# A change to a kernel

A Trainium2 kernel in Tile for eight cores. Each change is traced through the code before it is run; then its result is given, and at the end why.

## The inputs

From the reference program:

~~~python
D_MODEL = 1024
BATCH = 1
SEQ = 256
DEPTH = 2
MEM_LEN = 256
N_EVEN = (DEPTH + 1) // 2
N_ODD = DEPTH // 2
EPS = 1e-6
NEG_BIG = -1e30
TINY = 1e-30
HGRN_HEADS = 4
HGRN_DK = 128
HGRN_DV = 128
HGRN_WIDTH = HGRN_HEADS * HGRN_DK
HGRN_CHUNK = 64
CONV_CH = D_MODEL - HGRN_WIDTH
CONV_WIDTH = 31
EVEN_IN = 4 * HGRN_WIDTH + 2 * CONV_CH
DA_HEADS = 8
DA_HEAD_DIM = 64
DA_VDIM = 2 * DA_HEAD_DIM
ODD_IN = 3 * DA_HEADS * 2 * DA_HEAD_DIM
Q_BLOCK = 128
REL_BUCKETS = 32
REL_MAX_DIST = 128
XA_HEADS = 4
XA_HEAD_DIM = D_MODEL // XA_HEADS
N_GROUPS = 4
EXPERTS_PER_GROUP = 4
N_EXPERTS = N_GROUPS * EXPERTS_PER_GROUP
TOP_K = 2
EXPERT_FF = 512
kernel_name = "hybrid_hgrn2_conv_diffattn_hmoe"
_drawn_inputs = setup_float32
def setup_float32(seed: int = 0) -> dict:
    key = jax.random.key(0)
    ks = iter(jax.random.split(key, 40))
    nrm = lambda shape, scale: jax.random.normal(next(ks), shape, jnp.float32) * scale
    gain = lambda shape: 1.0 + nrm(shape, 0.05)
    D = D_MODEL
    return {
        "x": nrm((BATCH, SEQ, D), 1.0),
        "mem": nrm((BATCH, MEM_LEN, D), 1.0),
        "rel_bias": nrm((REL_BUCKETS, DA_HEADS), 0.5),
        "mem_norm_g": gain((D,)),
        "final_norm_g": gain((D,)),
        "hgrn_lb": nrm((N_EVEN, HGRN_WIDTH), 0.5),
        "norm_mix_g": gain((DEPTH, D)),
        "norm_xattn_g": gain((DEPTH, D)),
        "norm_ffn_g": gain((DEPTH, D)),
        "even_w_in": nrm((N_EVEN, D, EVEN_IN), D ** -0.5),
        "even_w_out": nrm((N_EVEN, HGRN_HEADS * HGRN_DV + CONV_CH, D), (HGRN_HEADS * HGRN_DV + CONV_CH) ** -0.5),
        "hgrn_norm_g": gain((N_EVEN, HGRN_DV)),
        "conv_dw": nrm((N_EVEN, CONV_WIDTH, CONV_CH), CONV_WIDTH ** -0.5),
        "conv_db": nrm((N_EVEN, CONV_CH), 0.02),
        "conv_ln_g": gain((N_EVEN, CONV_CH)),
        "conv_ln_b": nrm((N_EVEN, CONV_CH), 0.02),
        "odd_w_qkv": nrm((N_ODD, D, ODD_IN), D ** -0.5),
        "odd_w_out": nrm((N_ODD, DA_HEADS * DA_VDIM, D), (DA_HEADS * DA_VDIM) ** -0.5),
        "lam_q1": nrm((N_ODD, DA_HEAD_DIM), 0.1),
        "lam_k1": nrm((N_ODD, DA_HEAD_DIM), 0.1),
        "lam_q2": nrm((N_ODD, DA_HEAD_DIM), 0.1),
        "lam_k2": nrm((N_ODD, DA_HEAD_DIM), 0.1),
        "subln_g": gain((N_ODD, DA_VDIM)),
        "xa_wq": nrm((DEPTH, D, D), D ** -0.5),
        "xa_wkv": nrm((DEPTH, D, 2 * D), D ** -0.5),
        "xa_wo": nrm((DEPTH, D, D), D ** -0.5),
        "moe_w_grp": nrm((DEPTH, D, N_GROUPS), D ** -0.5),
        "moe_b_grp": nrm((DEPTH, N_GROUPS), 0.01),
        "moe_w_exp": nrm((DEPTH, D, N_EXPERTS), D ** -0.5),
        "moe_b_exp": nrm((DEPTH, N_EXPERTS), 0.01),
        "moe_w1": nrm((DEPTH, N_EXPERTS, D, EXPERT_FF), D ** -0.5),
        "moe_w3": nrm((DEPTH, N_EXPERTS, D, EXPERT_FF), D ** -0.5),
        "moe_w2": nrm((DEPTH, N_EXPERTS, EXPERT_FF, D), EXPERT_FF ** -0.5),
    }
def setup_float32(seed=0):
    import zlib
    import numpy as np
    out = dict(_drawn_inputs(seed))
    spreads = {}
    factors = {'moe_b_grp': 3.312, 'moe_b_exp': 8.0}
    for name, (base, spread) in spreads.items():
        noise = np.random.default_rng([zlib.crc32(name.encode()), seed]).standard_normal(out[name].shape)
        drawn = base * np.exp(spread * noise) if base else spread * noise
        out[name] = __import__('jax').numpy.asarray(drawn.astype(out[name].dtype))
    for name, factor in factors.items():
        out[name] = (out[name] * factor).astype(out[name].dtype)
    return out
def setup_inputs():
    return {k: jnp.asarray(v).astype(jnp.bfloat16) for k, v in setup_float32(0).items()}
~~~

## The kernel

This version passes the check below. Parts that the changes do not touch are left out, as marked.

~~~python
import math
import ml_dtypes
import numpy as np
import concourse.bass as bass
from concourse import mybir
BF = mybir.dt.bfloat16
F32 = mybir.dt.float32
A = mybir.AluOpType
AF = mybir.ActivationFunctionType
X = mybir.AxisListType.X
G8 = [list(range(8))]
EPS = 1e-6
LN_EXP = "natural_log_exp_and_others"
def input_shard_spec():
    return {
        "moe_w1": (None, ("core_a", "core_b", "hbm"), None, None),
        "moe_w3": (None, ("core_a", "core_b", "hbm"), None, None),
        "moe_w2": (None, ("core_a", "core_b", "hbm"), None, None),
    }
def _hgrn_masks():
    s = np.arange(128)[:, None]
    t = np.arange(128)[None, :]
    ms = [s == t]
    for l in range(7):
        b = 1 << l
        ms.append((s // (2 * b) == t // (2 * b)) & (s % (2 * b) < b) & (t % (2 * b) >= b))
    return np.stack(ms, 1).astype(ml_dtypes.bfloat16)
# ... lines 28 to 42 left out
def kernel(tc, ins, outs):
    nc = tc.nc
    V, S, P, T, Q = nc.vector, nc.scalar, nc.gpsimd, nc.tensor, nc.sync
# ... lines 46 to 50 left out
    with ExitStack() as es:
        cp = es.enter_context(tc.sbuf_pool(name="const", bufs=1))
        wp = es.enter_context(tc.sbuf_pool(name="weights", bufs=1))
        sp = es.enter_context(tc.sbuf_pool(name="work", bufs=1))
        pp = es.enter_context(tc.psum_pool(name="ps", bufs=8))
        def ps(dt=F32):
            return pp.tile([128, 512 if dt == F32 else 1024], dt, tag="ps", name="ps")
        def act(out, in_, func, scale=1.0, bias=None, accum=None):
            kw = {}
            if bias is not None:
                kw["bias"] = bias
            if accum is not None:
                kw["accum_out"] = accum
            return S.activation(out, in_, func, scale=scale, **kw)
        def bc(ap, axis, n):
            a = ap.unsqueeze(axis)
            shp = list(a.shape)
            shp[axis] = n
            return a.broadcast_to(shp)
        def exchange(dst, src, *, gather=False):
            with tc.collective(replica_groups=G8, shared_outs=[dst], sems=1) as cc:
                if gather:
                    inc = cc.remote_dma_broadcast_einops(dst, src, remote_sem=cc.sems[0], repeat="R p f -> S p R f")
                else:
                    inc = cc.remote_dma_broadcast_einops(dst, src, remote_sem=cc.sems[0], rearrange="R p S f -> S p R f")
                cc.wait_inc(cc.sems[0], inc, acquire=[dst])
# ... lines 77 to 82 left out
        ones = cp.tile([128, 128], BF, name="ones")
        V.memset(ones[:], 1.0)
        warm = cp.tile([128, 512], BF, name="warm")
        V.memset(warm[:], 0.0)
        def warm_pe(n):
            p_ = ps()
            while n > 0:
                w_ = 512 if n >= 1 else 256
                T.matmul(p_[:, 0:w_], lhsT=ones[:], rhs=warm[:, 0:w_], start=True, stop=True)
                n -= 1
        eps = cp.tile([128, 1], F32, name="eps")
        V.memset(eps[:], EPS)
        one = cp.tile([128, 1], F32, name="one")
        V.memset(one[:], 1.0)
        def gate(dma, inst):
            if inst is not None:
                tc.add_manual_dep(dma.ins, inst.ins.name,
                                  mybir.DependencyInfo(mybir.DependencyClass.Sync, mybir.DependencyReason.DATA),
                                  reason="paced load")
        queue = []
        smalls = []
        def small(out, in_):
            smalls.append(lambda: Q.dma_start(out=out, in_=in_))
        n_late = 0
        def pump(nbytes, after=None, late=True):
            while queue and nbytes > 0:
                n, fn = queue.pop(0)
                gate(fn(), after)
                nbytes -= n
                if smalls and (late or len(smalls) > n_late):
                    gate(smalls.pop(0)(), after)
        def load(tile_ap, src, nbytes):
            queue.append((nbytes, lambda: Q.dma_start(out=tile_ap, in_=src)))
        flip_d = nc.inline_tensor(np.eye(128, dtype=np.float32)[::-1].astype(ml_dtypes.bfloat16), name="c_flip")
        flip = cp.tile([128, 128], BF, name="flip")
        ident = cp.tile([128, 128], BF, name="ident")
        vec = cp.tile([128, 128], BF, name="vec")
# ... lines 120 to 122 left out
        def vrow(eng, name, ap, n):
            nonlocal r
            eng.dma_start(out=vec[r:r + n, :], in_=ap)
            rows[name] = r
            r += n
        xf = sp.tile([128, 2, 1024], BF, tag="mr", name="xf")
        w_in = wp.tile([128, 8, 6, 128], BF, tag="w_in", name="w_in")
        win_v = ins["even_w_in"][0].rearrange("(k p) n -> p k n", p=128)
        def load_win(j):
            Q.dma_start(out=w_in[:, :, j, :], in_=win_v[:, :, bass.ds(grp * 128 + 512 * j, 128)])
# ... lines 133 to 141 left out
        memt = sp.tile([128, 2, 1024], BF, tag="mp", name="memt")
# ... lines 143 to 147 left out
        hm = cp.tile([128, 1], F32, name="hm")
        Q.dma_start(out=hm[:], in_=hm_d[bass.ds(pid, 1), :].rearrange("a p -> p a"))
        masks = cp.tile([128, 8, 128], BF, name="masks")
        Q.dma_start(out=masks[:], in_=masks_d[:, :, :])
        load_win(3)
        xl = sp.tile([32, 1024], BF, tag="xl", name="xl")
        for hf in range(2):
            small(xl[16 * hf:16 * hf + 16, :], ins["x"][0, bass.ds(pid * 16 + 128 * hf, 16), :])
        vec2 = cp.tile([128, 128], BF, name="vec2")
# ... lines 157 to 168 left out
        for l in range(2):
            if l == 0:
                n_early = len(smalls)
            w = wp.tile([128, 8, 20], BF, name=f"wr{l}")
# ... lines 173 to 175 left out
            b_ = cp.tile([32, 20], BF, name=f"rb{l}")
# ... lines 177 to 179 left out
        tb = cp.tile([33, 1], BF, name="tb")
        V.memset(tb[:], -1e30)
        small(tb[0:32, :], ins["rel_bias"][:, bass.ds(pid, 1)])
        oh = sp.tile([33, 512], BF, tag="m_oh", name="oh")
        small(oh[:], oh_d[:, :])
        lamv = cp.tile([128, 4, 64], BF, name="lamv")
# ... lines 186 to 190 left out
        for l in range(2):
            w = wp.tile([128, 8, 2, 128], BF, name=f"wkv{l}")
# ... lines 193 to 196 left out
        def load_big(name, ap, tag):
            w = wp.tile([128, 8, 1024], BF, tag=tag, name=name)
            v_ = ap.rearrange("(k p) n -> p k n", p=128)
            for c in range(8):
                load(w[:, c, :], v_[:, c, :], 262144)
            return w
        def load_moe(l):
            res = {}
            for e in range(2):
                for nm in ("moe_w1", "moe_w3"):
                    res[nm, e] = wp.tile([128, 8, 512], BF, tag=f"{nm}_{e}", name=f"{nm}_{l}_{e}")
                w2 = res["moe_w2", e] = wp.tile([128, 4, 1024], BF, tag=f"w2_{e}", name=f"moe_w2_{l}_{e}")
                v2 = ins["moe_w2"][l, e].rearrange("(k p) n -> p k n", p=128)
                for fp in range(2):
                    for nm in ("moe_w1", "moe_w3"):
                        v_ = ins[nm][l, e].rearrange("(k p) n -> p k n", p=128)
                        for c in range(2):
                            load(res[nm, e][:, 4 * c:4 * c + 4, 256 * fp:256 * fp + 256],
                                 v_[:, 4 * c:4 * c + 4, 256 * fp:256 * fp + 256], 262144)
                    for f in (2 * fp, 2 * fp + 1):
                        load(w2[:, f, :], v2[:, f, :], 262144)
            return res
# ... lines 219 to 225 left out
        moe0 = load_moe(0)
# ... lines 227 to 230 left out
        vt = cp.tile([128, 256], F32, name="vt")
        V.tensor_copy(vt[:, 0:128], pv[:, 0:128])
        warm_pe(3)
        def vcol(name, n=1, off=0):
            return vt[:, rows[name] + off:rows[name] + off + n]
        def row_rstd(ssum, n, shape, tag, scale_n=None):
            l_ = sp.tile(shape, F32, tag=tag + "l", name="lnv")
            act(l_[:], ssum, AF.Ln, scale=1.0 / n, bias=eps[0:shape[0], :])
            r_ = sp.tile(shape, F32, tag=tag + "r", name="rstd")
            act(r_[:], l_[:], AF.Exp, scale=-0.5)
            return r_
        def norm_transpose(src, gcols, dst, both, scr):
            ss = sp.tile([128, 2], F32, tag="nt_ss", name="ss", bufs=2)
            rs = [None, None]
            junk_t = sp.tile([128, 1024], BF, tag="gd", name="junk")
            for t in (1, 0):
# ... lines 247 to 250 left out
                else:
                    act(junk[:], src[:, t, :], AF.Square, accum=ss[:, t:t + 1])
                if not both:
                    rs[t] = row_rstd(ss[:, t:t + 1], 1024, [128, 1], f"nt{t}")[:]
            yield
            if both:
                r_ = row_rstd(ss[:], 1024, [128, 2], "ntm")
                rs = [r_[:, 0:1], r_[:, 1:2]]
            pts, xns = {}, {}
            def scale_t(t):
                xn = xns[t] = sp.tile([128, 1024], BF, tag=scr[t], name="xn")
                (P if both else V).tensor_scalar(out=xn[:], in0=src[:, t, :], scalar1=rs[t], scalar2=None, op0=A.mult)
            def tr(t):
                pt = pts[t] = ps(BF)
                for k in range(8):
                    T.transpose(pt[:, 128 * k:128 * k + 128], xns[t][:, 128 * k:128 * k + 128], ident[:])
            def evac_v(t):
                V.tensor_tensor(out=dst[:, :, 128 * t:128 * t + 128],
                                in0=pts[t][:].rearrange("p (k t) -> p k t", k=8),
                                in1=bc(gcols, 2, 128), op=A.mult)
            if both:
                scale_t(1)
# ... lines 273 to 278 left out
                for k in range(8):
                    act(dst[:, k, 0:128], pts[0][:, 128 * k:128 * k + 128], AF.Copy, scale=gcols[:, k:k + 1])
                yield
                return
            scale_t(1)
            tr(1)
            warm_pe(3)
            scale_t(0)
            tr(0)
            warm_pe(5)
            evac_v(1)
            V.tensor_tensor(out=dst[:, 0:5, 0:128], in0=pts[0][:, 0:640].rearrange("p (k t) -> p k t", k=5),
                            in1=bc(gcols[:, 0:5], 2, 128), op=A.mult)
            for k in range(5, 8):
                act(dst[:, k, 0:128], pts[0][:, 128 * k:128 * k + 128], AF.Copy, scale=gcols[:, k:k + 1])
            yield
        diag = wp.tile([128, 31, 128], BF, tag="diag", name="diag")
        dve_taps = []
        for w_ in range(31):
            if w_ % 3 == 0:
                dve_taps.append(w_)
            else:
                P.tensor_scalar(out=diag[:, w_, :], in0=ident[:], scalar1=vcol("dw", 1, w_), scalar2=None, op0=A.mult)
        def dve_diag(n):
            for _ in range(min(n, len(dve_taps))):
                w_ = dve_taps.pop(0)
                V.tensor_scalar(out=diag[:, w_, :], in0=ident[:], scalar1=vcol("dw", 1, w_), scalar2=None, op0=A.mult)
        dve_diag(5)
        hT = sp.tile([128, 8, 256], BF, tag="ha", name="hT")
        nx = norm_transpose(xf, vcol("mix", 8), hT, False, ("t4", "nt_xn"))
        next(nx)
        S.preload_act_table_set("sigmoid_and_others")
        next(nx)
        dve_diag(20)
        memT = sp.tile([128, 8, 256], BF, name="memT")
        nm = norm_transpose(memt, vcol("mem", 8), memT, True, ("t4", "nt_xn"))
        next(nm)
        def proj(j, sl, n):
            p_ = ps()
            for k in range(8):
                T.matmul(p_[:, 0:n], lhsT=w_in[:, k, j, :], rhs=hT[:, k, sl], start=(k == 0), stop=(k == 7))
            return p_
        p_zf = proj(1, slice(0, 256), 256)
        fz = sp.tile([128, 2, 128], F32, tag="or1r", name="fz")
        Z = sp.tile([128, 3, 128], F32, tag="or1l", name="Z")
        act(fz[:].rearrange("p a b -> p (a b)"), p_zf[:, 0:256], AF.Sigmoid)
        act(Z[:, 0:2, :].rearrange("p a b -> p (a b)"), p_zf[:, 0:256], AF.Sigmoid, scale=-1.0)
        V.tensor_scalar(out=fz[:], in0=fz[:], scalar1=1e-30, scalar2=None, op0=A.max)
        p_zq = proj(0, slice(128, 256), 128)
        sq_ = sp.tile([128, 128], F32, name="sgq")
        act(sq_[:], p_zq[:, 0:128], AF.Sigmoid)
        zb0 = sp.tile([128, 2, 128], BF, name="zb0")
        qf = sp.tile([128, 128], F32, name="qf")
        V.tensor_tensor(out=qf[:], in0=sq_[:], in1=p_zq[:, 0:128], op=A.mult)
        V.tensor_copy(zb0[:, 1, :], qf[:])
        V.tensor_tensor(out=Z[:, 2, :], in0=qf[:], in1=fz[:, 1, :], op=A.mult)
        vtok = sp.tile([128, 2, 128], BF, name="vtok")
        sgg = sp.tile([128, 128], F32, name="sgg")
        scv = sp.tile([128, 158], F32, name="scv")
        ub = sp.tile([128, 158], BF, name="ub")
        pay = sp.tile([128, 8, 4, 16], BF, name="pay")
        def split(hi, lo, f):
            act(hi, f, AF.Copy)
            return V.tensor_tensor(out=lo, in0=f, in1=hi, op=A.subtract)
        def mem_kv(l):
            if l:
                kvp = sp.tile([128, 512], BF, tag="xl", name="kvp1")
            else:
                kvp = (sp.tile([128, 256], BF, tag="gp", name="kp0"), sp.tile([128, 256], BF, tag="m_oh0", name="vp0"))
# ... lines 348 to 355 left out
        kvr = [(sp.tile([128, 8, 256], BF, name="kr0"), sp.tile([128, 8, 256], BF, name="vr0")), wp.tile([128, 8, 512], BF, tag="w_in", name="kvr1")]
        def kt_of(l, c):
            return kvr[0][0][:, c, :] if l == 0 else kvr[1][:, c, 0:256]
        def v_of(l, c, m):
            if l == 0:
                return kvr[0][1][:, c, 128 * m:128 * m + 128]
            return kvr[1][:, c, 256 + 128 * m:384 + 128 * m]
        pr_ = {}
        def bg0():
            p_zi = pr_["zi"] = ps()
            for t in range(2):
                for k in range(8):
                    T.matmul(p_zi[:, 128 * t:128 * t + 128], lhsT=hT[:, k, 128 * t:128 * t + 128], rhs=w_in[:, k, 2, :],
                             start=(k == 0), stop=(k == 7))
        def bg1():
            pr_["cv"] = proj(5, slice(98, 256), 158)
            V.tensor_copy(vtok[:].rearrange("p a b -> p (a b)"), pr_["zi"][:, 0:256])
        def bg2():
            pr_["cu"] = proj(4, slice(98, 256), 158)
            act(scv[:], pr_["cv"][:, 0:158], AF.Sigmoid)
        def bg3():
            S.preload_act_table_set(LN_EXP)
            pr_["zg"] = proj(3, slice(128, 256), 128)
        def conv(lo, hi):
            for w_ in range(lo, hi):
                T.matmul(pr_["c"][:, 0:128], lhsT=diag[:, w_, :], rhs=ub[:, w_:w_ + 128], start=(w_ == 0), stop=(w_ == 30))
        def bg4():
            pr_["c"] = ps()
            V.tensor_tensor(out=ub[:], in0=scv[:], in1=pr_["cu"][:, 0:158], op=A.mult)
            V.tensor_scalar(out=ub[:, 0:30], in0=ub[:, 0:30], scalar1=hm[:], scalar2=None, op0=A.mult)
            conv(0, 16)
            next(nm)
            V.tensor_scalar(out=sgg[:], in0=pr_["zg"][:, 0:128], scalar1=-80.0, scalar2=None, op0=A.max)
        def bg5():
            conv(16, 31)
            act(sgg[:], sgg[:], AF.Exp, scale=-1.0)
        def bg6():
            act(sgg[:], sgg[:], AF.Ln, bias=one[:])
            cf = sp.tile([128, 8, 16], F32, name="cf")
            V.tensor_scalar(out=cf[:].rearrange("p s i -> p (s i)"), in0=pr_["c"][:, 0:128],
                            scalar1=vcol("db"), scalar2=None, op0=A.add)
            V.tensor_copy(pay[:, :, 2, :], cf[:])
            V.tensor_tensor(out=pay[:, :, 3, :], in0=cf[:], in1=pay[:, :, 2, :], op=A.subtract)
            pr_["cf"] = cf
# ... lines 400 to 402 left out
        def gram(i, kk, qq):
            T.matmul(grams[i // 4][:, 128 * (i % 4):128 * (i % 4) + 128], lhsT=kk, rhs=qq, start=True, stop=True)
        kb0 = sp.tile([128, 128], BF, name="kb0")
        act(kb0[:], Z[:, 1, :], AF.Copy)
        gram(0, kb0[:], zb0[:, 1, :])
        mg = sp.tile([128, 8, 128], BF, tag="gd", name="mg")
        def mask_grams(b):
            V.tensor_tensor(out=mg[:, 4 * b:4 * b + 4, :], in0=grams[b][:].rearrange("p (a t) -> p a t", a=4),
                            in1=masks[:, 4 * b:4 * b + 4, :], op=A.mult)
        tot = fz
        zb = None
        for l in range(7):
            B = 1 << l
            nb2 = 64 // B
            zb = sp.tile([128, 2, 128], BF, tag="zb", name="zb", bufs=3)
            if l in (3, 4):
                P.tensor_copy(zb[:], Z[:, 1:3, :])
            else:
                act(zb[:], Z[:, 1:3, :], AF.Copy)
            gram(1 + l, zb[:, 0, :], zb[:, 1, :])
            tv = tot[:].rearrange("p a (n two) -> p a n two", two=2)
            qv = Z[:, 2, :].rearrange("p (n two b) -> p n two b", two=2, b=B)[:, :, 1, :]
            if l < 6:
                nt = sp.tile([128, 2, nb2], F32, name=f"tot{l}")
                V.tensor_tensor(out=nt[:], in0=tv[:, :, :, 0], in1=tv[:, :, :, 1], op=A.mult)
            V.tensor_tensor(out=qv, in0=qv, in1=bc(tv[:, 1, :, 0], 2, B), op=A.mult)
            kv = Z[:, 0:2, :].rearrange("p a (n two b) -> p a n two b", two=2, b=B)[:, :, :, 0, :]
            V.tensor_tensor(out=kv, in0=kv, in1=bc(tv[:, :, :, 1], 3, B), op=A.mult)
            if l == 5:
                mask_grams(0)
# ... lines 433 to 436 left out
        zo = sp.tile([128, 2, 128], BF, name="zo")
        act(zo[:, 1, :], Z[:, 2, :], AF.Copy)
        act(zo[:, 0, :], Z[:, 0, :], AF.Copy, scale=hm[:])
        p_go = ps()
        T.matmul(p_go[:, 0:128], lhsT=zo[:, 0, :], rhs=zo[:, 1, :], start=True, stop=True)
        mask_grams(1)
        go = sp.tile([128, 128], BF, name="go")
        act(go[:], p_go[:, 0:128], AF.Copy)
        p_o = ps()
        for i in range(8):
            T.matmul(p_o[:, 0:128], lhsT=vtok[:, 1, :], rhs=mg[:, i, :], start=(i == 0), stop=False)
        T.matmul(p_o[:, 0:128], lhsT=vtok[:, 0, :], rhs=go[:], start=False, stop=True)
        bgs[6]()
        osq = sp.tile([128, 128], BF, tag="m_h1", name="osq", bufs=2)
        act(osq[:], p_o[:, 0:128], AF.Square)
        p_os = ps()
        T.matmul(p_os[:, 0:128], lhsT=ones[:], rhs=osq[:], start=True, stop=True)
        next(nm)
        lno = sp.tile([128, 128], F32, tag="lno", name="lno")
        act(lno[:], p_os[:, 0:128], AF.Ln, scale=1.0 / 128, bias=eps[:])
        V.scalar_tensor_tensor(out=lno[:], in0=lno[:], scalar=0.5, in1=sgg[:], op0=A.mult, op1=A.add)
        orstd = sp.tile([128, 128], F32, tag="orstd", name="orstd")
        act(orstd[:], lno[:], AF.Exp, scale=-1.0)
        V.scalar_tensor_tensor(out=orstd[:], in0=p_o[:, 0:128], scalar=vcol("hg"), in1=orstd[:], op0=A.mult, op1=A.mult)
        V.tensor_copy(pay[:, :, 0, :], orstd[:].rearrange("p (s i) -> p s i", s=8))
        pay_done = V.tensor_tensor(out=pay[:, :, 1, :], in0=orstd[:].rearrange("p (s i) -> p s i", s=8),
                                   in1=pay[:, :, 0, :], op=A.subtract)
        rt = sp.tile([128, 8, 64], BF, name="rt")
        exchange(rt[:], pay[:].rearrange("p s a i -> p s (a i)"))
        next(nm)
        pump(5 << 18, pay_done, False)
        pxl = ps(BF)
        for k in range(8):
            T.transpose(pxl[:, 32 * k:32 * k + 32], xl[:, 128 * k:128 * k + 128], ident[0:32, 0:32])
        x0 = sp.tile([128, 8, 32], F32, tag="xres", name="x0", bufs=3)
        V.tensor_copy(x0[:], pxl[:, 0:256].rearrange("p (k t) -> p k t", k=8))
        pv2 = ps(BF)
        T.transpose(pv2[:, 0:128], vec2[:], ident[:])
        V.tensor_copy(vt[:, 128:256], pv2[:, 0:128])
        rtv = rt[:].rearrange("p (g h) (a i) -> p g h a i", h=2, a=4)
        cat = sp.tile([128, 8, 2, 32], BF, tag="cat", name="cat")
        for j_ in range(2):
            P.tensor_copy(cat[:, 0:4, j_, :].rearrange("p g (h i) -> p g h i", h=2), rtv[:, :, :, j_, :])
        cr = sp.tile([128, 4, 32], F32, name="cr")
        V.tensor_tensor(out=cr[:].rearrange("p g (h i) -> p g h i", h=2), in0=rtv[:, :, :, 2, :], in1=rtv[:, :, :, 3, :], op=A.add)
        crb = sp.tile([128, 4, 32], BF, name="crb")
        V.tensor_copy(crb[:].rearrange("p g (h i) -> p g h i", h=2), rtv[:, :, :, 2, :])
        csq = sp.tile([128, 4, 32], BF, name="csq")
        V.tensor_tensor(out=csq[:], in0=cr[:], in1=cr[:], op=A.mult)
        p_st = ps()
        for g in range(4):
            T.matmul(p_st[:, 0:32], lhsT=ones[:], rhs=crb[:, g, :], start=(g == 0), stop=(g == 3))
        for g in range(4):
            T.matmul(p_st[:, 32:64], lhsT=ones[:], rhs=csq[:, g, :], start=(g == 0), stop=(g == 3))
        kv0 = mem_kv(0)
        st = sp.tile([128, 2, 32], F32, name="st")
        V.tensor_scalar(out=st[:].rearrange("p a b -> p (a b)"), in0=p_st[:, 0:64], scalar1=1.0 / 512, scalar2=None, op0=A.mult)
        mu2 = sp.tile([128, 32], F32, name="mu2")
        V.tensor_tensor(out=mu2[:], in0=st[:, 0, :], in1=st[:, 0, :], op=A.mult)
        V.tensor_tensor(out=mu2[:], in0=st[:, 1, :], in1=mu2[:], op=A.subtract)
        V.tensor_scalar(out=mu2[:], in0=mu2[:], scalar1=0.0, scalar2=None, op0=A.max)
        crs = row_rstd(mu2[:], 1, [128, 32], "cr")
        cn = sp.tile([128, 4, 32], F32, name="cn")
        V.tensor_tensor(out=cn[:], in0=cr[:], in1=bc(st[:, 0, :], 1, 4), op=A.subtract)
        V.tensor_tensor(out=cn[:], in0=cn[:], in1=bc(vcol("lng", 4), 2, 32), op=A.mult)
        V.tensor_tensor(out=cn[:], in0=cn[:], in1=bc(crs[:], 1, 4), op=A.mult)
        V.tensor_tensor(out=cn[:], in0=cn[:], in1=bc(vcol("lnb", 4), 2, 32), op=A.add)
        S.preload_act_table_set("silu_and_others")
        ce = sp.tile([128, 4, 32], F32, name="ce")
        act(ce[:], cn[:], AF.Silu)
        kv_i = act(kv0[0][0][:], kv0[1][:, 0:256], AF.Copy)
        exchange(kvr[0][0][:], kv0[0][0][:], gather=True)
        pump(5 << 18, kv_i, False)
        V.tensor_copy(cat[:, 4:8, 0, :], ce[:])
        V.tensor_tensor(out=cat[:, 4:8, 1, :], in0=ce[:], in1=cat[:, 4:8, 0, :], op=A.subtract)
        S.preload_act_table_set(LN_EXP)
        def linear(w, rhs, fill=()):
            p_ = ps()
            for k in range(8):
                for m in range(8):
                    T.matmul(p_[:, 32 * m:32 * m + 32], lhsT=w[:, k, 128 * m:128 * m + 128], rhs=rhs[:, k, :],
                             start=(k == 0 and m == 0), stop=(k == 7), skip_group_check=True)
                if k in fill:
                    warm_pe(1)
            return p_
        def linear2(w, rhs):
            p_ = ps()
            for k in range(8):
                for m in range(8):
                    T.matmul(p_[:, 64 * m:64 * m + 64], lhsT=w[:, k, 128 * m:128 * m + 128],
                             rhs=rhs[:, k, :, :].rearrange("p a t -> p (a t)"), start=(k == 0 and m == 0),
                             stop=(k == 7), skip_group_check=True)
            return p_[:].rearrange("p (k a t) -> p k a t", k=8, a=2)
        def residual2(x_, pv_, nm):
            y = sp.tile([128, 8, 32], F32, tag="xres", name=nm, bufs=3)
            V.tensor_tensor(out=y[:], in0=x_[:], in1=pv_[:, :, 0, :], op=A.add)
            V.tensor_tensor(out=y[:], in0=y[:], in1=pv_[:, :, 1, :], op=A.add)
            return y
        def v3(p_):
            return p_[:, 0:256].rearrange("p (k t) -> p k t", k=8)
        res_i = [None]
        def residual(x_, p_, nm):
            y = sp.tile([128, 8, 32], F32, tag="xres", name=nm, bufs=3)
            res_i[0] = V.tensor_tensor(out=y[:], in0=x_[:], in1=v3(p_), op=A.add)
            return y
        def stats(x_, want_sq=False):
            s_ = sp.tile([128, 8, 32], BF, tag="st_sq", name="s_", bufs=2)
            act(s_[:], x_[:], AF.Square)
            p_ = ps()
            for k in range(8):
                T.matmul(p_[:, 0:32], lhsT=ones[:], rhs=s_[:, k, :], start=(k == 0), stop=(k == 7))
            r_ = row_rstd(p_[:, 0:32], 1024, [128, 32], "tok")
            return (r_, s_) if want_sq else r_
        def gained(x_, gname, l, dt=BF):
            y = sp.tile([128, 8, 32], dt, tag="xg" if dt == BF else "xgf", name="xg")
            V.tensor_tensor(out=y[:], in0=x_[:], in1=bc(vcol(gname, 8, 8 * l), 2, 32), op=A.mult)
            return y
        def cross_attn(x_, l, wq, wo):
            rs = stats(x_)
            if l == 0:
                v_i = act(kv0[0][1][:], kv0[1][:, 256:512], AF.Copy)
                exchange(kvr[0][1][:], kv0[0][1][:], gather=True)
                pump(7 << 18, v_i)
            xg = gained(x_, "xat", l)
            pq = linear(wq, xg)
            warm_pe(2)
            qT = sp.tile([128, 8, 32], BF, tag="qT", name="qT")
            V.scalar_tensor_tensor(out=qT[:], in0=v3(pq), scalar=1.0 / 16, in1=bc(rs[:], 1, 8), op0=A.mult, op1=A.mult)
            sc = ps()
            for h in range(4):
                for d in range(2):
                    T.matmul(sc[32 * h:32 * h + 32, 0:256], lhsT=qT[:, 2 * h + d, :], rhs=kt_of(l, 2 * h + d),
                             start=(d == 0), stop=(d == 1), tile_position=(0, 32 * h))
            warm_pe(5)
            mx = sp.tile([128, 1], F32, tag="xa_mx", name="mx")
            V.tensor_reduce(out=mx[:], in_=sc[:, 0:256], axis=X, op=A.max, negate=True)
            pr = sp.tile([128, 256], BF, tag="xa_p", name="pr")
            sm = sp.tile([128, 1], F32, tag="xa_s", name="sm")
            act(pr[:], sc[:, 0:256], AF.Exp, bias=mx[:], accum=sm[:])
            V.reciprocal(out=sm[:], in_=sm[:])
            V.tensor_scalar(out=pr[:], in0=pr[:], scalar1=sm[:], scalar2=None, op0=A.mult)
            pt = ps(BF)
            for m in range(2):
                T.transpose(pt[:, 128 * m:128 * m + 128], pr[:, 128 * m:128 * m + 128], ident[:])
            warm_pe(1)
            prT = sp.tile([128, 2, 128], BF, tag="xa_pt", name="prT")
            V.tensor_copy(prT[:].rearrange("p a b -> p (a b)"), pt[:, 0:256])
            po = ps()
            for c in range(8):
                for m in range(2):
                    T.matmul(po[:, 32 * c:32 * c + 32], lhsT=v_of(l, c, m),
                             rhs=prT[:, m, 32 * (c // 2):32 * (c // 2) + 32], start=(m == 0), stop=(m == 1))
            warm_pe(1)
            oT = sp.tile([128, 8, 32], BF, tag="xa_o", name="oT")
            V.tensor_copy(oT[:], v3(po))
            p_wo = linear(wo, oT, () if l else (4, 5, 6))
            warm_pe(2.5)
            return residual(x_, p_wo, f"xattn{l}")
        def moe(x_, l, wts, hooks, fill=None):
            rs, s_ = stats(x_, True)
            xg = gained(x_, "ffn", l, F32)
            xhl = sp.tile([128, 2, 8, 32], BF, name=f"xhl{l}", tag="xhl")
            warm_pe(1)
            hp = sp.tile([128, 8, 32], BF, tag="moe_h", name="hp")
            hp_i = V.tensor_tensor(out=hp[:], in0=xg[:], in1=bc(rs[:], 1, 8), op=A.mult)
            ha = sp.tile([128, 8, 256], BF, tag="ha", name="ha")
            exchange(ha[:], hp[:].rearrange("p k t -> p (k t)"), gather=True)
            pump(int(hooks["h"] * (1 << 20)), hp_i)
            pl = ps()
            for k in range(8):
                T.matmul(pl[0:32, 32:33], lhsT=s_[:, k, :], rhs=ones[:, 0:1], start=(k == 0), stop=(k == 7))
            split(xhl[:, 0], xhl[:, 1], xg[:])
            warm_pe(2)
            for j_ in range(2):
                for k in range(8):
                    T.matmul(pl[0:32, 0:20], lhsT=xhl[:, j_, k, :], rhs=wr[l][:, k, :], start=(j_ + k == 0), stop=(j_ + k == 8))
            rt_ = row_rstd(pl[0:32, 32:33], 1024, [32, 1], "rt")
            L = sp.tile([32, 20], F32, tag="r_L", name="L")
            V.scalar_tensor_tensor(out=L[:], in0=pl[0:32, 0:20], scalar=rt_[:], in1=rb[l][:], op0=A.mult, op1=A.add)
            warm_pe(8)
            gm = sp.tile([32, 2], F32, tag="r_gm", name="gm")
            V.tensor_reduce(out=gm[:, 1:2], in_=L[:, 0:4], axis=X, op=A.max, negate=True)
            ge = sp.tile([32, 4], F32, tag="r_ge", name="ge")
            gs = sp.tile([32, 1], F32, tag="r_gs", name="gs")
            act(ge[:], L[:, 0:4], AF.Exp, bias=gm[:, 1:2], accum=gs[:])
            mk = sp.tile([32, 4], F32, tag="r_mk", name="mk")
            V.tensor_scalar(out=mk[:], in0=L[:, 0:4], scalar1=gm[:, 1:2], scalar2=0.0, op0=A.add, op1=A.is_lt)
            em = sp.tile([32, 4, 4], F32, tag="r_em", name="em")
            V.scalar_tensor_tensor(out=em[:], in0=bc(mk[:], 2, 4), scalar=-1e30,
                                   in1=L[:, 4:20].rearrange("p (a b) -> p a b", a=4), op0=A.mult, op1=A.add)
            emf = em[:].rearrange("p a b -> p (a b)")
            m8 = sp.tile([32, 8], F32, tag="r_m8", name="m8")
            V.max(out=m8[:], in_=emf)
            nv = sp.tile([32, 1], F32, tag="r_nv", name="nv")
            V.tensor_scalar(out=nv[:], in0=m8[:, 0:1], scalar1=-1.0, scalar2=None, op0=A.mult)
            pe = sp.tile([32, 16], F32, tag="r_pe", name="pe")
            act(pe[:], emf, AF.Exp, bias=nv[:])
            pz = sp.tile([32, 16], F32, tag="r_pz", name="pz")
            zs = sp.tile([32, 1], F32, tag="r_zs", name="zs")
            V.scalar_tensor_tensor(out=pz[:], in0=emf, scalar=m8[:, 1:2], in1=pe[:], op0=A.is_ge, op1=A.mult, accum_out=zs[:])
            V.tensor_tensor(out=zs[:], in0=zs[:], in1=gs[:], op=A.mult)
            V.reciprocal(out=zs[:], in_=zs[:])
            V.tensor_scalar(out=pz[:], in0=pz[:], scalar1=zs[:], scalar2=None, op0=A.mult)
            gd = sp.tile([32, 16, 32], BF, tag="gd", name="gd")
            V.tensor_tensor(out=gd[:], in0=bc(ident[0:32, 0:32], 1, 16), in1=bc(pz[:], 2, 32), op=A.mult)
            hv = ha[:].rearrange("p r (k t) -> p r k t", k=8)
            acc = [ps() for _ in range(4)]
            steps = [(e, f) for e in range(2) for f in range(4)]
            def up(e, f, parts=(0, 1), ph=None):
                ph = ph or ps()
                for i in parts:
                    nm_ = ("moe_w1", "moe_w3")[i]
                    for k in range(8):
                        T.matmul(ph[:, 256 * i:256 * i + 256], lhsT=wts[nm_, e][:, k, 128 * f:128 * f + 128],
                                 rhs=hv[:, :, k, :], start=(k == 0), stop=(k == 7))
                return ph
            def down(e, f, h2):
                for m in range(8):
                    T.matmul(acc[m // 2][:, 256 * (m % 2):256 * (m % 2) + 256],
                             lhsT=wts["moe_w2", e][:, f, 128 * m:128 * m + 128], rhs=h2[:],
                             start=(e == 0 and f == 0 and m % 2 == 0), stop=(e == 1 and f == 3),
                             skip_group_check=True)
            ph0 = up(0, 0)
            pg = ps()
            T.matmul(pg[:], lhsT=ones[0:32, :], rhs=gd[:].rearrange("p a b -> p (a b)"), start=True, stop=True)
            gp = sp.tile([128, 8, 64], BF, tag="gp", name="gp")
            S.preload_act_table_set("silu_and_others")
            gp_i = act(gp[:].rearrange("p a b -> p (a b)"), pg[:], AF.Copy)
            ga = sp.tile([128, 8, 64], BF, tag="ga", name="ga")
            exchange(ga[:], gp[:])
            pump(hooks["g"] << 20, gp_i)
            prev = []
            for e, f in steps:
                ph = ph0 if (e, f) == (0, 0) else up(e, f)
                h1 = sp.tile([128, 256], BF, tag="m_h1", name="h1", bufs=2)
                act(h1[:], ph[:, 0:256], AF.Silu)
                h2 = sp.tile([128, 256], BF, tag="m_h2", name="h2", bufs=3)
# ... lines 674 to 677 left out
                if (e, f) in hooks:
                    pump(int(hooks[e, f] * (1 << 20)), h2_i)
                prev.append((e, f, h2))
                if len(prev) > 2:
# ... lines 682 to 685 left out
            mp = sp.tile([128, 8, 8, 32], BF, tag="mp", name="mp")
            for b in range(4):
                src = acc[b][:].rearrange("p (m s t) -> p m s t", m=2, s=8)
                dst = mp[:, :, 2 * b:2 * b + 2, :].rearrange("p s m t -> p m s t")
                if b % 2:
                    mp_i = act(dst, src, AF.Copy)
                else:
                    V.tensor_copy(dst, src)
            if fill is not None:
                fill()
            else:
                warm_pe(10)
            mr = sp.tile([128, 8, 256], BF, tag="mr", name="mr")
            exchange(mr[:], mp[:].rearrange("p s m t -> p s (m t)"))
            pump(int(hooks.get("rs", 0) * (1 << 20)), mp_i)
            prs = ps()
            for r_ in range(8):
                T.matmul(prs[:, 0:256], lhsT=ident[:], rhs=mr[:, r_, :], start=(r_ == 0), stop=(r_ == 7))
            y = sp.tile([128, 8, 32], F32, tag="xres", name=f"moe_x{l}", bufs=3)
            V.tensor_tensor(out=y[:], in0=x_[:], in1=v3(prs), op=A.add)
            return y
        x1 = residual2(x0, linear2(w_out0, cat), "x1")
        kv1 = None
        x2 = cross_attn(x1, 0, wq0, wo0)
        wqkv = wp.tile([128, 8, 3, 128], BF, tag="diag", name="wqkv")
        qkv_v = ins["odd_w_qkv"][0].rearrange("(k p) n -> p k n", p=128)
        for j in range(3):
            load(wqkv[:, :, j, :], qkv_v[:, :, bass.ds(pid * 128 + 1024 * j, 128)], 262144)
        w_out1 = load_big("w_out1", ins["odd_w_out"][0], "bigA")
        wq1 = load_big("wq1", ins["xa_wq"][1], "bigB")
        wo1 = load_big("wo1", ins["xa_wo"][1], "bigC")
        lin_d = nc.dram_tensor("bias_line", [1, 512], BF)
        kv1 = None
        def fill0():
            nonlocal kv1
            kv1 = mem_kv(1)
            V.tensor_copy(kv1[0][:], kv1[1][:])
            pb = ps()
            T.matmul(pb[0:1, :], lhsT=tb[:], rhs=oh[:], start=True, stop=True)
            lin = sp.tile([1, 512], BF, name="lin")
            V.tensor_copy(lin[:], pb[0:1, :])
            S.dma_start(out=lin_d[:, :], in_=lin[:])
        x3 = moe(x2, 0, moe0, {"h": 1.5, "g": 3, (0, 0): 1.5, (0, 2): 2, "rs": 1.25}, fill0)
        bias = wp.tile([128, 256], BF, name="bias")
        Q.dma_start(out=bias[:], in_=_toeplitz(lin_d))
        lp = cp.tile([128, 2, 64], F32, name="lp")
        ls = cp.tile([128, 2], F32, name="ls")
        for i in range(2):
            V.tensor_tensor(out=lp[:, i, :], in0=lamv[:, 2 * i, :], in1=lamv[:, 2 * i + 1, :], op=A.mult)
        V.tensor_reduce(out=ls[:], in_=lp[:], axis=X, op=A.add)
        act(ls[:], ls[:], AF.Exp)
        lam_init = 0.8 - 0.6 * math.exp(-0.3)
        nlam = cp.tile([128, 1], F32, name="nlam")
        V.tensor_tensor(out=nlam[:], in0=ls[:, 1:2], in1=ls[:, 0:1], op=A.subtract)
        V.tensor_scalar(out=nlam[:], in0=nlam[:], scalar1=-lam_init, scalar2=None, op0=A.add)
        subg = cp.tile([128, 1], F32, name="subg")
        V.tensor_scalar(out=subg[:], in0=vcol("sub"), scalar1=1.0 - lam_init, scalar2=None, op0=A.mult)
        moe1 = load_moe(1)
        warm_pe(3)
        rs = stats(x3)
        xg = gained(x3, "mix", 1, F32)
        hp = sp.tile([128, 8, 32], BF, tag="moe_h", name="hp1")
        hp_i = V.tensor_tensor(out=hp[:], in0=xg[:], in1=bc(rs[:], 1, 8), op=A.mult)
        h1a = sp.tile([128, 8, 256], BF, tag="ha", name="h1a")
        exchange(h1a[:], hp[:].rearrange("p k t -> p (k t)"), gather=True)
        pump(13 << 18, hp_i)
        hv = h1a[:].rearrange("p r (k h i) -> p h r k i", k=8, h=2)
        warm_pe(10)
        qk = sp.tile([128, 2, 256], BF, name="qk")
        for j in range(2):
            p_ = ps()
            for k in range(8):
                T.matmul(p_[:, 0:256], lhsT=wqkv[:, k, j, :], rhs=hv[:, :, :, k, :], start=(k == 0), stop=(k == 7))
            if j == 0:
                act(qk[:, j, :], p_[:, 0:256], AF.Copy, scale=0.125)
            else:
                V.tensor_copy(qk[:, j, :], p_[:, 0:256])
        scs = [[None, None], [None, None]]
        for hf in (1, 0):
            nk = 128 * (hf + 1)
            b_ = bias[:, 128:256] if hf == 0 else bias[:, 0:256]
            for m in range(2):
                sc = scs[hf][m] = ps()
                T.matmul(sc[:, 0:nk], lhsT=flip[:], rhs=b_, start=True, stop=False)
                T.matmul(sc[:, 0:nk], lhsT=qk[64 * m:64 * m + 64, 0, 128 * hf:128 * hf + 128],
                         rhs=qk[64 * m:64 * m + 64, 1, 0:nk], start=False, stop=True)
        p_v = ps()
        for k in range(8):
            T.matmul(p_v[:, 0:256], lhsT=wqkv[:, k, 2, :], rhs=hv[:, :, :, k, :], start=(k == 0), stop=(k == 7))
        prs_, sts_ = [], []
        for hf in (1, 0):
            prs_.insert(0, sp.tile([128, 2, 256], BF, tag="da_p", name="pr", bufs=2))
            sts_.insert(0, sp.tile([128, 4], F32, tag="da_s", name="st_", bufs=2))
        for hf in (1, 0):
            nk = 128 * (hf + 1)
            for m in range(2):
                V.tensor_reduce(out=sts_[hf][:, m:m + 1], in_=scs[hf][m][:, 0:nk], axis=X, op=A.max, negate=True)
                act(prs_[hf][:, m, 0:nk], scs[hf][m][:, 0:nk], AF.Exp, bias=sts_[hf][:, m:m + 1],
                    accum=sts_[hf][:, 2 + m:3 + m])
        vT = sp.tile([128, 256], BF, tag="m_h2", name="vT", bufs=3)
        act(vT[:], p_v[:, 0:256], AF.Copy)
        p_vt = ps(BF)
        for t in range(2):
            T.transpose(p_vt[:, 128 * t:128 * t + 128], vT[:, 128 * t:128 * t + 128], ident[:])
        v1 = sp.tile([128, 2, 128], BF, name="v1")
        act(v1[:].rearrange("p a b -> p (a b)"), p_vt[:, 0:256], AF.Copy)
        later = []
        po = ps()
        pay1 = sp.tile([128, 8, 2, 16], BF, name="pay1")
        for hf in (1, 0):
            nk = 128 * (hf + 1)
            pr, st_ = prs_[hf], sts_[hf]
            E = V if hf else P
            V.reciprocal(out=st_[:, 2:4], in_=st_[:, 2:4])
            E.tensor_tensor(out=st_[:, 3:4], in0=st_[:, 3:4], in1=nlam[:], op=A.mult)
            E.tensor_scalar(out=pr[:, 1, 0:nk], in0=pr[:, 1, 0:nk], scalar1=st_[:, 3:4], scalar2=None, op0=A.mult)
            at = sp.tile([128, 256], BF, tag="da_a", name="at", bufs=2)
            V.scalar_tensor_tensor(out=at[:, 0:nk], in0=pr[:, 0, 0:nk], scalar=st_[:, 2:3], in1=pr[:, 1, 0:nk],
                                   op0=A.mult, op1=A.add)
            pt = ps(BF)
            for c in range(hf + 1):
                T.transpose(pt[:, 128 * c:128 * c + 128], at[:, 128 * c:128 * c + 128], ident[:])
            a_ = sp.tile([128, 256], BF, tag="da_t", name="a_", bufs=2)
            V.tensor_copy(a_[:, 0:nk], pt[:, 0:nk])
            for c in range(hf + 1):
                T.matmul(po[:, 128 * hf:128 * hf + 128], lhsT=v1[:, c, :], rhs=a_[:, 128 * c:128 * c + 128],
                         start=(c == 0), stop=(c == hf))
            osq1 = sp.tile([128, 128], BF, tag="m_h1", name="osq1", bufs=2)
            act(osq1[:], po[:, 128 * hf:128 * hf + 128], AF.Square)
            p_s1 = ps()
            T.matmul(p_s1[:, 0:128], lhsT=ones[:], rhs=osq1[:], start=True, stop=True)
            lo1 = sp.tile([128, 128], F32, tag="lno" if hf else "or1l", name="lo1")
            act(lo1[:], p_s1[:, 0:128], AF.Ln, scale=1.0 / 128, bias=eps[:])
            ors = sp.tile([128, 128], F32, tag="orstd" if hf else "or1r", name="ors")
            act(ors[:], lo1[:], AF.Exp, scale=-0.5)
            later.append((hf, ors))
            if hf == 0:
                for h_, o_ in later:
                    pay1_i = V.scalar_tensor_tensor(
                        out=pay1[:, :, h_, :], in0=po[:, 128 * h_:128 * h_ + 128].rearrange("p (s i) -> p s i", s=8),
                        scalar=subg[:], in1=o_[:].rearrange("p (s i) -> p s i", s=8), op0=A.mult, op1=A.mult)
        warm_pe(5)
        cat1 = sp.tile([128, 8, 32], BF, name="cat1")
        exchange(cat1[:], pay1[:].rearrange("p s h i -> p s (h i)"))
        exchange(kvr[1][:], kv1[0][:], gather=True)
        p_x4 = linear(w_out1, cat1)
        warm_pe(2)
        x4 = residual(x3, p_x4, "x4")
        pump(11 << 18, res_i[0])
        x5 = cross_attn(x4, 1, wq1, wo1)
        x6 = moe(x5, 1, moe1, {"h": 1.25, "g": 9})
        sq6 = sp.tile([128, 8, 32], BF, tag="st_sq", name="sq6", bufs=2)
        act(sq6[:], x6[:], AF.Square)
        xg = gained(x6, "fin", 0)
        pf = ps(BF)
        for k in range(8):
            T.transpose(pf[0:32, 128 * k:128 * k + 128], xg[:, k, :], ident[:])
        p6 = ps()
        for k in range(8):
            T.matmul(p6[0:32, 0:1], lhsT=sq6[:, k, :], rhs=ones[:, 0:1], start=(k == 0), stop=(k == 7))
        r6 = row_rstd(p6[0:32, 0:1], 1024, [32, 1], "r6")
        yo = sp.tile([32, 1024], BF, tag="xl", name="yo")
        V.tensor_scalar(out=yo[:], in0=pf[0:32, :], scalar1=r6[:], scalar2=None, op0=A.mult)
        ya = wp.tile([32, 8, 1024], BF, tag="w_in", name="ya")
        exchange(ya[:], yo[:], gather=True)
        ov = out_d[0].rearrange("(h r i) d -> h i r d", h=2, r=8)
        for hf in range(2):
            (Q if hf else S).dma_start(out=ov[hf], in_=ya[16 * hf:16 * hf + 16, :, :])
def _toeplitz(lin_d):
    a = lin_d[:, :]
    return bass.AP(a.tensor, 0, [[1, 128], [1, 256]])
~~~

## The check

Each version is built for the chip and then run in the instruction-level simulator with its race detector on. The run must end, and the outputs must be finite and agree with the reference within bounds. A version can fail by a data race, a semaphore race, a deadlock, NaN or inf, wrong values, a read of memory that it has not written, or a refusal by the build. The simulator fills memory that was never written with NaN and refuses most reads of bytes that still belong to an earlier tile. Tile gives a tile its slot at its first write; tiles of one tag take their slots in the order in which the code first writes them, while other ready work may be reordered; a deadlock over slots is found when the kernel is built. The race detector takes semaphore waits and drains, with what follows from them, as order. Queue order serves between TensorE's matmuls and transposes, except in the row-tile case below; on another engine it does not order a compute instruction's write after an earlier compute instruction's read, whatever the distance. It also counts as data races, when nothing orders them, two engines on one PSUM bank and 32-partition quadrant, reads included; two matmuls from different row tiles of one tiling mode into one bank and quadrant; and two Pool instructions in which different Q7 cores both read or both write the same 16 partitions, the cores being counted from each operand's start partition. A wait on an engine's compute instruction covers its earlier compute instructions. Most reads of SBUF or PSUM bytes last written under another tensor's name are refused, padding included.

## Change 1, to the kernel above

~~~diff
--- before.py
+++ after.py
@@ -728,6 +728,15 @@
         x3 = moe(x2, 0, moe0, {"h": 1.5, "g": 3, (0, 0): 1.5, (0, 2): 2, "rs": 1.25}, fill0)
         bias = wp.tile([128, 256], BF, name="bias")
         Q.dma_start(out=bias[:], in_=_toeplitz(lin_d))
+        moe1 = load_moe(1)
+        warm_pe(3)
+        rs = stats(x3)
+        xg = gained(x3, "mix", 1, F32)
+        hp = sp.tile([128, 8, 32], BF, tag="moe_h", name="hp1")
+        hp_i = V.tensor_tensor(out=hp[:], in0=xg[:], in1=bc(rs[:], 1, 8), op=A.mult)
+        h1a = sp.tile([128, 8, 256], BF, tag="ha", name="h1a")
+        exchange(h1a[:], hp[:].rearrange("p k t -> p (k t)"), gather=True)
+        pump(13 << 18, hp_i)
         lp = cp.tile([128, 2, 64], F32, name="lp")
         ls = cp.tile([128, 2], F32, name="ls")
         for i in range(2):
@@ -740,15 +749,6 @@
         V.tensor_scalar(out=nlam[:], in0=nlam[:], scalar1=-lam_init, scalar2=None, op0=A.add)
         subg = cp.tile([128, 1], F32, name="subg")
         V.tensor_scalar(out=subg[:], in0=vcol("sub"), scalar1=1.0 - lam_init, scalar2=None, op0=A.mult)
-        moe1 = load_moe(1)
-        warm_pe(3)
-        rs = stats(x3)
-        xg = gained(x3, "mix", 1, F32)
-        hp = sp.tile([128, 8, 32], BF, tag="moe_h", name="hp1")
-        hp_i = V.tensor_tensor(out=hp[:], in0=xg[:], in1=bc(rs[:], 1, 8), op=A.mult)
-        h1a = sp.tile([128, 8, 256], BF, tag="ha", name="h1a")
-        exchange(h1a[:], hp[:].rearrange("p k t -> p (k t)"), gather=True)
-        pump(13 << 18, hp_i)
         hv = h1a[:].rearrange("p r (k h i) -> p h r k i", k=8, h=2)
         warm_pe(10)
         qk = sp.tile([128, 2, 256], BF, name="qk")
@@ -771,7 +771,9 @@
                          rhs=qk[64 * m:64 * m + 64, 1, 0:nk], start=False, stop=True)
         p_v = ps()
         for k in range(8):
-            T.matmul(p_v[:, 0:256], lhsT=wqkv[:, k, 2, :], rhs=hv[:, :, :, k, :], start=(k == 0), stop=(k == 7))
+            for c in range(2):
+                T.matmul(p_v[:, 128 * c:128 * c + 128], lhsT=hv[:, c, :, k, :], rhs=wqkv[:, k, 2, :],
+                         start=(k == 0 and c == 0), stop=(k == 7), skip_group_check=True)
         prs_, sts_ = [], []
         for hf in (1, 0):
             prs_.insert(0, sp.tile([128, 2, 256], BF, tag="da_p", name="pr", bufs=2))
@@ -782,23 +784,20 @@
                 V.tensor_reduce(out=sts_[hf][:, m:m + 1], in_=scs[hf][m][:, 0:nk], axis=X, op=A.max, negate=True)
                 act(prs_[hf][:, m, 0:nk], scs[hf][m][:, 0:nk], AF.Exp, bias=sts_[hf][:, m:m + 1],
                     accum=sts_[hf][:, 2 + m:3 + m])
-        vT = sp.tile([128, 256], BF, tag="m_h2", name="vT", bufs=3)
-        act(vT[:], p_v[:, 0:256], AF.Copy)
-        p_vt = ps(BF)
-        for t in range(2):
-            T.transpose(p_vt[:, 128 * t:128 * t + 128], vT[:, 128 * t:128 * t + 128], ident[:])
         v1 = sp.tile([128, 2, 128], BF, name="v1")
-        act(v1[:].rearrange("p a b -> p (a b)"), p_vt[:, 0:256], AF.Copy)
+        act(v1[:].rearrange("p a b -> p (a b)"), p_v[:, 0:256], AF.Copy)
         later = []
         po = ps()
+        for hf in (1, 0):
+            E, st_ = (V if hf else P), sts_[hf]
+            nk = 128 * (hf + 1)
+            V.reciprocal(out=st_[:, 2:4], in_=st_[:, 2:4])
+            E.tensor_tensor(out=st_[:, 3:4], in0=st_[:, 3:4], in1=nlam[:], op=A.mult)
+            E.tensor_scalar(out=prs_[hf][:, 1, 0:nk], in0=prs_[hf][:, 1, 0:nk], scalar1=st_[:, 3:4], scalar2=None, op0=A.mult)
         pay1 = sp.tile([128, 8, 2, 16], BF, name="pay1")
         for hf in (1, 0):
             nk = 128 * (hf + 1)
             pr, st_ = prs_[hf], sts_[hf]
-            E = V if hf else P
-            V.reciprocal(out=st_[:, 2:4], in_=st_[:, 2:4])
-            E.tensor_tensor(out=st_[:, 3:4], in0=st_[:, 3:4], in1=nlam[:], op=A.mult)
-            E.tensor_scalar(out=pr[:, 1, 0:nk], in0=pr[:, 1, 0:nk], scalar1=st_[:, 3:4], scalar2=None, op0=A.mult)
             at = sp.tile([128, 256], BF, tag="da_a", name="at", bufs=2)
             V.scalar_tensor_tensor(out=at[:, 0:nk], in0=pr[:, 0, 0:nk], scalar=st_[:, 2:3], in1=pr[:, 1, 0:nk],
                                    op0=A.mult, op1=A.add)
~~~

### Trace

1. The diff, hunk by hunk.
   - Hunk 1 inserts the block `moe1 = load_moe(1)` … `pump(13 << 18, hp_i)` right after the `bias` DMA, ahead of the lambda block. It touches the weight tags of `load_moe(1)`, tags `st_sq`, `tokl`, `tokr`, `xgf`, `moe_h`, `ha`, PSUM tag `ps`, the load queue and one exchange.
   - Hunk 2 removes that same block from its old place after `subg`.
   - Hunk 3 replaces eight matmuls into `p_v[:, 0:256]` by sixteen into `p_v[:, 128*c:128*c+128]`, with operands swapped and a new `start` rule.
   - Hunk 4 drops `vT` (tag `m_h2`), `p_vt` (tag `ps`) and two transposes. `v1` is copied from `p_v`. The reciprocal, the `nlam` product and the scaling of `pr[:, 1]` move into their own loop over `hf`, before `pay1`.

2. Hunks 1 and 2: does any moved line read a name made later? The block reads `x3`, `ones`, `eps`, `vcol("mix", 8, 8)` and the load functions. All exist, and `x3` is returned by `moe(x2, 0, ...)`. The lambda lines read `lamv`, `ls` and `vcol("sub")`, none of which the block makes. The block binds `rs`, `xg`, `hp`, `hp_i`, `h1a`; the lambda block rebinds none of them. `hv` is still formed after both.

3. Does the move alter a first-write order within a tag? The lambda block makes only `lp`, `ls`, `nlam`, `subg` in `cp`, each with its own name and one buffer. It makes no `ps` tile. So the sequences for `ps`, `st_sq`, `moe_h` and `ha` are what they were, and no new slot cycle arises.

4. Could the pump order change what `lamv` holds? `lamv` is a small load or an earlier DMA; its exact line is left out. Its readers only move later in the code, past `pump(13 << 18, hp_i)`. That pump pops the same 13 entries of 262144 bytes, because `load_moe(1)` is still queued before it and nothing else is queued between. A write of `lamv` that preceded the old reads precedes the new ones as well. The gate instruction `hp_i` no longer has the lambda operations before it on VectorE, which matters only if they depended on a gated load, and then in the opposite direction: formerly the load came after them. Now `lp` waits on nothing the pump supplies that it did not need before. Closed.

5. Activation tables. After the `Silu` activations of `moe`, the first transcendental was `act(ls[:], ls[:], AF.Exp)`; it is now the `Ln` in `row_rstd`. The Trainium skill's ScalarE activation page says a back-end pass places a load before each activation needing one, so the function met first may change without changing results. Copy and Square sit between without harm.

6. Hunk 3, the operand shapes. `hv = h1a[:].rearrange("p r (k h i) -> p h r k i", k=8, h=2)`: the row of 256 splits as k stride 32, h stride 16, i stride 1, with r stride 256. `hv[:, c, :, k, :]` is [128, 8, 16] with steps 256 and 1, so 128 stationary columns, starting at element 32k + 16c. For k=0, c=0 that is 0; for k=3, c=1 it is 112; for k=7, c=1 it is 240, ending at 7·256 + 240 + 15 = 2047, the last element of the tile's 2048. No overrun. The moving operand `wqkv[:, k, 2, :]` is [128, 128]. Contraction is 128 partitions in both, and the output is 128 by 128 fp32, 512 bytes per partition, within one 2 KiB bank.

7. Is a stationary operand with two free dimensions legal? The SBUF page of the Trainium skill describes an operand as one start address and step/count pairs in a 4-D layout, with partitions from dim 0; this pattern has partition plus two steps and stays within its row. Both operands are bf16 in SBUF. The printed code otherwise uses stationary operands with one free dimension, so acceptance by the builder rests on that general layout. A small residue of doubt stays here.

8. The accumulation flags. `start=(k == 0 and c == 0)`. The first matmul clears the bits of the whole bank on all four quadrants and writes columns 0–127, setting their bits. The second, k=0 and c=1, has no start: bits of columns 128–255 are clear, so it overwrites. At k=3 both column ranges have set bits and add. At k=7 both add and carry stop. The PSUM page names exactly this idiom: `first_mm` on the first matmul in the bank only, with later groups on disjoint columns. Had `start` been true for c=1, k=0, it would have cleared c=0's bits and lost its partial sum; the condition avoids that. TensorE keeps matmuls in order, and no other matmul shares the tile's bank.

9. Are the values those of the old path? Old: `p_v` held [v-dim, token], rounded to bf16 in `vT`, transposed in halves of 128, giving `v1[:, t, :]` as [token, v-dim]. New: `lhsT.T @ rhs` gives row r·16 + i of half c and column v-dim, the same order as the old columns (h, r, i). Then `act(v1..., p_v[:, 0:256])` rounds once to bf16. The reader `lhsT=v1[:, c, :]` gets keys on partitions, as before. The sums are the same products.

10. Removed tiles. `vT` took one of three `m_h2` slots between the `h2` tiles of the two `moe` calls; without it the next `h2` tile takes whichever slot is released, with no reader left over. `p_vt` was one `ps` tile. First writes now run: the `warm_pe(10)` tile, two qk tiles, four `scs`, `p_v` (eight), then `pt`, `po`, `p_s1`. `pt` needs the warm tile's slot, free after its matmuls; `po` and `p_s1` need the qk tiles', freed by the copies into `qk`. ScalarE's copy of `p_v` needs only PE work already issued. No cycle.

11. The split loop. First trip hf=1: VectorE, nk=256; second hf=0: Pool, nk=128. Each reads `sts_[hf]` columns 2 and 3, written by the `accum` of the two Exps, and `prs_[hf][:, 1, 0:nk]`, written by Exp. For hf=0, only columns 0–127 are written and only those are read. `nlam` is written before. Pool touches SBUF only, starting at partition 0 in every operand, so each core works on its own 16 partitions.

12. Do the later readers pair with the right state? In the second loop `pr, st_ = prs_[hf], sts_[hf]` rebinds both, and `nk` is recomputed; `E` is not used further. `at` reads `st_[:, 2:3]` as the reciprocal, taken exactly once, and `pr[:, 1, 0:nk]`, scaled exactly once. `da_p` and `da_s` have two buffers, so both halves live together. The Pool write of half 0 followed by the VectorE read is a dependency through named tiles, which Tile orders by semaphore.

13. Exchange order: rs of `moe` 0, this gather, then `cat1` and `kvr[1]`, unchanged, all cores running one program. The destination `ha` is acquired by `cc.wait_inc(..., acquire=[dst])` before `hv` is read.

14. Weighing. No ordering, space or value fault follows from the printed lines. The riskiest new access is the sixteen-matmul group on one bank with a two-step stationary pattern; `start=(k == 0 and c == 0)` together with bank-wide clearing closes the values, and the 4-D operand layout supports the pattern. The forecast is a pass, with the remaining risk on the builder's acceptance of that stationary operand.

Verdict before the run: it passes the check (chance of passing: 88 in 100).

### Result

The version was refused by the build.

~~~text
AssertionError: matmul: the stationary operand (lhsT) lowers to [[2048, 128], [256, 8], [1, 16]], which must be a [K, M] pattern with exactly one free dimension (got 3 dims including the partition dim); slice or rearrange lhsT so its free dims merge (the compiler back end: "RHS AP can only have one free dimension")
~~~

## Trying a fix

The message refuses a stationary operand of [256, 8] and [1, 16] beside the partitions [2048, 128]. That is `lhsT=hv[:, c, :, k, :]`, which hunk 3 made stationary: the rank stride of `h1a` is 256, the 16 tokens of a half are adjacent, and no single step covers the 128 columns. Step 7 rested on the general operand layout, but `lhsT` must have exactly one free dimension. As a moving operand the two-step view was accepted. The repair here supplies each half's 128 tokens of one `k` contiguously, in the same r, i order. Slicing by rank would give 16 output partitions at unaligned starts, so two VectorE copies regroup `h1a`. They fill a 4096-byte tile of tag `mp`, idle between the two `moe` calls. The other printed `lhsT` operands have one free step.

~~~diff
--- before.py
+++ after.py
@@ -770,8 +770,11 @@
                 T.matmul(sc[:, 0:nk], lhsT=qk[64 * m:64 * m + 64, 0, 128 * hf:128 * hf + 128],
                          rhs=qk[64 * m:64 * m + 64, 1, 0:nk], start=False, stop=True)
+        hvt = sp.tile([128, 2, 8, 128], BF, tag="mp", name="hvt")
+        for c in range(2):
+            V.tensor_copy(hvt[:, c, :, :].rearrange("p k (r i) -> p r k i", r=8), hv[:, c, :, :, :])
         p_v = ps()
         for k in range(8):
             for c in range(2):
-                T.matmul(p_v[:, 128 * c:128 * c + 128], lhsT=hv[:, c, :, k, :], rhs=wqkv[:, k, 2, :],
+                T.matmul(p_v[:, 128 * c:128 * c + 128], lhsT=hvt[:, c, k, :], rhs=wqkv[:, k, 2, :],
                          start=(k == 0 and c == 0), stop=(k == 7), skip_group_check=True)
         prs_, sts_ = [], []
~~~

`hvt[:, c, k, :]` is 128 adjacent elements, one free dimension. Each copy has three free dimensions on both sides, as `dst` in `moe` has, and keeps the bf16 values. Tag `mp` needs no new space; its slot passes from the first `mp`, once sent, to `hvt`, then after sixteen matmuls to the second `mp`, without a cycle. The transposes stay removed. Remaining risks are the early reuse of a sent tile and a later fault that the refusal hid. Chance of passing: 88 in 100.

The patched version passed the check.

The pass confirms that one free dimension in `lhsT` was what the build lacked, and that the swapped operands give right values; the patched version was not run on a chip. The patch cures the fault for the check and keeps the transposes out, but the `p_v` matmuls no longer read `h1a` directly. "As a moving operand the two-step view was accepted" is inexact: the accepted moving operand was `hv[:, :, :, k, :]`, with three free dimensions, h at step 16, r at 256 and i at 1. "16 output partitions at unaligned starts" is too broad: of the starts 16·r, those with even r are multiples of 32. Hunks 1 and 4 were not tested alone.

## Why change 1 failed

The rule comes from the message: a matmul's stationary operand must be [K, M] with exactly one free dimension. That a moving operand may have several is shown by the kernel before the change, which passes with `rhs=hv[:, :, :, k, :]`. Before the change `hv` appeared only as `rhs`, and `wqkv[:, k, 2, :]`, whose step is 1, was stationary. The swap exchanged these roles and took that protection away.

On a chip. The build refuses this version, so no program exists and nothing reaches a chip.

The trace in hindsight. Step 7 went wrong. It asked the right question, "Is a stationary operand with two free dimensions legal?", and answered it with the SBUF page's "4-D layout", leaving only "a small residue of doubt". That page describes operands in general; that a matmul's stationary operand may use every dim was assumed.

Step 6 had already computed the deciding facts, "steps 256 and 1". Step 7 also noted a warning and passed over it: the rest of the printed code has one free dimension in every `lhsT`. Step 14 repeated the error by saying the layout "supports the pattern".

The values of step 9 and the flags of step 8 held: the patched version keeps both, and only regroups the tokens before the swap.

Step 10's list also stops short: the trip with hf=0 writes a further `pt` and `p_s1`. That omission did not decide this result.

To carry over. When a change swaps a matmul's operands, write out the new `lhsT` as [step, count] pairs and check that its free dims merge into one; being legal as a moving operand does not show it.
